# A change to a kernel

A Trainium2 kernel in Tile for eight cores. Each change is traced through the code before it is run; then its result is given, and at the end why.

## The inputs

From the reference program:

~~~python
D_MODEL = 1024
BATCH = 1
SEQ = 256
DEPTH = 1
CHUNK = 64
Q_BLOCK = 2 * CHUNK
HEAD_DIM = 64
CONV_CH = 256
CONV_W = 3
SB_HEADS = 6
FOX_HEADS = 6
SB_DIM = SB_HEADS * HEAD_DIM
FOX_DIM = FOX_HEADS * HEAD_DIM
D_MIX = CONV_CH + SB_DIM + FOX_DIM
D_IN = 3 * CONV_CH + 3 * SB_DIM + 3 * FOX_DIM + FOX_HEADS
N_MOD = 6
N_EXPERTS = 32
TOP_K = 4
D_EXPERT = D_MODEL
SWIGLU_ALPHA = 1.702
SWIGLU_LIMIT = 7.0
EPS = 1e-6
kernel_name = 'hybrid_conv_stickbreak_fox_moe_adaln'
_drawn_inputs = setup_float32
def setup_float32(seed: int = 0) -> dict:
    key = jax.random.key(0)
    ks = jax.random.split(key, 24)
    nrm = jax.random.normal
    f32 = jnp.float32
    L, D, E = DEPTH, D_MODEL, N_EXPERTS
    return {
        'x': nrm(ks[0], (BATCH, SEQ, D), f32),
        'c': nrm(ks[1], (BATCH, D), f32),
        'norm1_g': 1.0 + 0.05 * nrm(ks[2], (L, D), f32),
        'w_ada': 0.5 * D ** -0.5 * nrm(ks[3], (L, D, N_MOD * D), f32),
        'b_ada': 0.02 * nrm(ks[4], (L, N_MOD * D), f32),
        'w_in': D ** -0.5 * nrm(ks[5], (L, D, D_IN), f32),
        'conv_w': CONV_W ** -0.5 * nrm(ks[6], (L, CONV_W, CONV_CH), f32),
        'sb_q_g': 1.0 + 0.05 * nrm(ks[7], (L, HEAD_DIM), f32),
        'sb_k_g': 1.0 + 0.05 * nrm(ks[8], (L, HEAD_DIM), f32),
        'fox_q_g': 1.0 + 0.05 * nrm(ks[9], (L, HEAD_DIM), f32),
        'fox_k_g': 1.0 + 0.05 * nrm(ks[10], (L, HEAD_DIM), f32),
        'fox_f_b': 2.0 + 0.5 * nrm(ks[11], (L, FOX_HEADS), f32),
        'out_norm_g': 1.0 + 0.05 * nrm(ks[12], (L, D_MIX), f32),
        'w_out': D_MIX ** -0.5 * nrm(ks[13], (L, D_MIX, D), f32),
        'norm2_g': 1.0 + 0.05 * nrm(ks[14], (L, D), f32),
        'router_w': D ** -0.5 * nrm(ks[15], (L, D, E), f32),
        'router_b': 0.01 * nrm(ks[16], (L, E), f32),
        'w_mlp1': D ** -0.5 * nrm(ks[17], (L, E, D, 2 * D_EXPERT), f32),
        'b_mlp1': 0.01 * nrm(ks[18], (L, E, 2 * D_EXPERT), f32),
        'w_mlp2': D_EXPERT ** -0.5 * nrm(ks[19], (L, E, D_EXPERT, D), f32),
        'b_mlp2': 0.01 * nrm(ks[20], (L, E, D), f32),
    }
def setup_float32(seed=0):
    import zlib
    import numpy as np
    out = dict(_drawn_inputs(seed))
    spreads = {}
    factors = {'sb_q_g': 5.896,
     'sb_k_g': 6.644,
     'fox_q_g': 6.262,
     'fox_k_g': 5.046,
     'router_b': 3.484,
     'b_mlp1': 28.214,
     'b_mlp2': 34.867}
    for name, (base, spread) in spreads.items():
        noise = np.random.default_rng([zlib.crc32(name.encode()), seed]).standard_normal(out[name].shape)
        drawn = base * np.exp(spread * noise) if base else spread * noise
        out[name] = __import__('jax').numpy.asarray(drawn.astype(out[name].dtype))
    for name, factor in factors.items():
        out[name] = (out[name] * factor).astype(out[name].dtype)
    return out
def setup_inputs():
    return {k: jnp.asarray(v).astype(jnp.bfloat16) for k, v in setup_float32(0).items()}
~~~

## The kernel

This version passes the check below.

~~~python
from concourse import mybir
import concourse.bass as bass
from concourse import dve_ops
BF = mybir.dt.bfloat16
F32 = mybir.dt.float32
AF = mybir.ActivationFunctionType
OP = mybir.AluOpType
AX = mybir.AxisListType
def input_shard_spec():
    a = ("core_a", "core_b", "hbm")
    return {
        "w_mlp1": (None, a, None, None),
        "w_mlp2": (None, a, None, None),
        "b_mlp1": (None, a, None),
        "b_mlp2": (None, a, None),
        "w_out": (None, None, a),
        "w_ada": (None, None, a),
        "b_ada": (None, a),
        "router_w": (None, a, None),
    }
def kernel(tc, ins, outs):
    with tc.sbuf_pool(name="sb", bufs=1) as sb, tc.psum_pool(name="ps", bufs=1) as pp:
        with tc.manual_schedule(engines={mybir.EngineType.Pool}):
            _body(tc, ins, outs, sb, pp)
def _body(tc, ins, outs, sb, pp):
    nc = tc.nc
    PE, ACT, DVE, POOL, SP = nc.tensor, nc.scalar, nc.vector, nc.gpsimd, nc.sync
    pid = nc.partition_id()
    seq = [0]
    def T(shape, dt=BF, name=None, tag=None, bufs=None):
        seq[0] += 1
        kw = {}
        if tag is not None:
            kw["tag"] = tag
        if bufs is not None:
            kw["bufs"] = bufs
        return sb.tile(shape, dt, name=name or f"t{seq[0]}", **kw)
    def P(bank, dt=F32, name=None):
        seq[0] += 1
        return pp.tile([128, 512 if dt == F32 else 1024], dt, name=name or f"p{seq[0]}", tag=f"b{bank}")
    mm = lambda out, lhsT, rhs, start=False, stop=False: PE.matmul(out, lhsT, rhs, start=start, stop=stop, skip_group_check=True)
    w1, w2 = ins["w_mlp1"][0], ins["w_mlp2"][0]
    ACT.preload_act_table_set("natural_log_exp_and_others")
    ones = T([128, 256], name="ones")
    DVE.memset(ones[:], 1.0)
    ident = T([128, 128], name="ident")
    POOL.affine_select(ident[:], ones[:, 0:128], pattern=[[1, 128]], compare_op=OP.is_equal, fill=0.0, base=0, channel_multiplier=-1)
    flow = []
    def stream(out, in_, depth=4):
        d = SP.dma_start(out=out, in_=in_)
        if len(flow) >= depth:
            tc.add_manual_dep(d.ins, flow[-depth].ins.name, mybir.DependencyInfo(mybir.DependencyClass.Sync, mybir.DependencyReason.DATA), reason="bounded prefetch")
        flow.append(d)
    crow = T([8, 128], name="crow")
    SP.dma_start(out=crow[:], in_=ins["c"][0].rearrange("(k p) -> k p", p=128))
    vr = T([64, 128], name="vr")
    DVE.memset(vr[:], 0.0)
    wav = ins["w_ada"][0].rearrange("(k p) f -> p k f", p=128)
    bar = T([6, 128], name="bar")
    ACT.dma_start(out=bar[:], in_=ins["b_ada"][0].rearrange("(j p) -> j p", p=128))
    x = T([128, 2, 1024], name="x", tag="w2", bufs=8)
    xv = ins["x"][0].rearrange("(b p) d -> p b d", p=128)
    for b in range(2):
        stream(x[:, b, :], xv[:, b, :], 3)
    wada = []
    for h in range(2):
        t = T([128, 4, 768], name=f"wada{h}", tag="w1", bufs=8)
        for g in range(2):
            stream(t[:, 2 * g:2 * g + 2, :], wav[:, 4 * h + 2 * g:4 * h + 2 * g + 2, :], 3)
        wada.append(t)
    wint = T([128, 8, 390], name="win", tag="w1", bufs=8)
    is6 = SP.snap(pid // 6) if hasattr(SP, "snap") else pid // 6
    is7 = SP.snap(pid // 7) if hasattr(SP, "snap") else pid // 7
    wiv = ins["w_in"][0].rearrange("(k p) f -> p k f", p=128)
    offs = []
    for p in range(3):
        off = 768 + 384 * pid + 128 * p - is6 * (3072 - 128 * p) - 256 * is7
        offs.append(nc.s_assert_within(off, 0, 2944, skip_runtime_bounds_check_because="in range for every rank"))
    for h in range(2):
        for p in range(3):
            wd = 134 if p == 2 else 128
            stream(wint[:, 4 * h:4 * h + 4, 128 * p:128 * p + wd], wiv[:, 4 * h:4 * h + 4, bass.ds(offs[p], wd)])
    wo = T([128, 8, 128], name="wo", tag="w2", bufs=8)
    wov = ins["w_out"][0]
    stream(out=wo[0:64, 0:6, :], in_=wov[256:640, :].rearrange("(r p) d -> p r d", p=64))
    stream(out=wo[64:128, 0:6, :], in_=wov[640:1024, :].rearrange("(r p) d -> p r d", p=64))
    stream(out=wo[:, 6:8, :], in_=wov[0:256, :].rearrange("(r p) d -> p r d", p=128))
    identf = T([128, 128], F32, name="identf")
    DVE.tensor_copy(identf[:], ident[:])
    msk = T([128, 384], name="msk")
    DVE.memset(msk[:, 128:256], 1.0)
    for o in (0, 256):
        POOL.affine_select(msk[:, o:o + 128], ones[:, 0:128], pattern=[[1, 128]], compare_op=OP.is_gt, fill=0.0, base=0, channel_multiplier=-1)
    tri = msk[:, 0:128]
    mneg = T([128, 384], name="mneg")
    DVE.tensor_scalar(mneg[:], msk[:], -1e30, None, OP.mult)
    DVE.memset(mneg[:, 128:256], 0.0)
    ntri = T([128, 128], name="ntri")
    negones = T([128, 128], name="negones")
    DVE.memset(negones[:], -1.0)
    POOL.affine_select(ntri[:], negones[:], pattern=[[-1, 128]], compare_op=OP.is_gt, fill=0.0, base=0, channel_multiplier=1)
    trie = T([128, 128], name="trie")
    POOL.affine_select(trie[:], ones[:, 0:128], pattern=[[1, 128]], compare_op=OP.is_ge, fill=0.0, base=0, channel_multiplier=-1)
    blk = T([128, 128], name="blk")
    DVE.memset(blk[:], 0.0)
    DVE.memset(blk[0:64, 0:64], 1.0 / 64)
    DVE.memset(blk[64:128, 64:128], 1.0 / 64)
    iota1 = T([128, 256], name="iota1")
    POOL.iota(iota1[:], pattern=[[1, 256]], base=1, channel_multiplier=0, allow_small_or_imprecise_dtypes=True)
    eps = T([128, 1], F32, name="eps")
    DVE.memset(eps[:], 1e-6)
    onesf = T([128, 128], F32, name="onesf")
    DVE.memset(onesf[:], 1.0)
    POOL.dma_start(out=vr[0:8, :], in_=ins["norm1_g"][0].rearrange("(k p) -> k p", p=128))
    POOL.dma_start(out=vr[8:16, :], in_=ins["norm2_g"][0].rearrange("(k p) -> k p", p=128))
    og = ins["out_norm_g"][0]
    POOL.dma_start(out=vr[16:22, 0:64], in_=og[256:640].rearrange("(r i) -> r i", i=64))
    POOL.dma_start(out=vr[16:22, 64:128], in_=og[640:1024].rearrange("(r i) -> r i", i=64))
    POOL.dma_start(out=vr[22:24, :], in_=og[0:256].rearrange("(r i) -> r i", i=128))
    POOL.dma_start(out=vr[24:30, :], in_=ins["conv_w"][0].rearrange("w (h i) -> (w h) i", i=128))
    for j, n in enumerate(["sb_q_g", "sb_k_g", "fox_q_g", "fox_k_g"]):
        POOL.dma_start(out=vr[30 + j:31 + j, 0:64], in_=ins[n][:, :])
    payf = T([128, 48], F32, name="payf")
    DVE.memset(payf[:, 0:16], 0.0)
    sbuf = [T([128, 2, 256], name=f"st{i}") for i in range(4)]
    for t in sbuf:
        DVE.memset(t[:], 0.0)
    vz = T([128, 4, 128], name="vz")
    DVE.memset(vz[:], 0.0)
    m67 = T([128, 8], F32, name="m67")
    DVE.memset(m67[:], 0.0)
    DVE.memset(m67[:, 6:8], 1.0)
    modall = T([128, 8, 6], F32, name="modall")
    recf = T([128, 8, 48], F32, name="recf")
    rec = T([64, 8, 256], name="rec")
    yall = T([128, 8, 256], name="yall")
    all3 = T([128, 8, 66], F32, name="all3")
    xall = T([128, 8, 256], name="xall")
    rec4 = [T([128, 8, 128], name=f"rec4{b}") for b in range(2)]
    rec5 = [T([128, 8, 128], name=f"rec5{b}") for b in range(2)]
    w1t, w2t = {}, {}
    for e in range(4):
        for q in range(4):
            t = T([128, 8, 512], name=f"w1_{e}_{q}", tag="w1", bufs=8)
            src = w1[e, :, 512 * q:512 * q + 512].rearrange("(k p) f -> p k f", p=128)
            for g in range(4):
                stream(t[:, 2 * g:2 * g + 2, :], src[:, 2 * g:2 * g + 2, :])
            w1t[e, q] = t
        for q in range(4):
            t = T([128, 2, 1024], name=f"w2_{e}_{q}", tag="w2", bufs=8)
            src = w2[e, 256 * q:256 * q + 256, :].rearrange("(k p) f -> p k f", p=128)
            for g in range(2):
                stream(t[:, g, :], src[:, g, :])
            w2t[e, q] = t
    with tc.collective(replica_groups=[list(range(8))], sems=10,
                       shared_outs=[t[:] for t in (modall, recf, rec, yall, all3, xall, *rec4, *rec5)]) as cc:
        def allgather(i, dst, src):
            cc.remote_dma_broadcast_einops(dst[:], src[:], remote_sem=cc.sems[i], repeat="R p f -> S p R f")
            cc.wait_inc(cc.sems[i], 16, acquire=[dst[:]])
        def alltoall(i, dst, src):
            cc.remote_dma_broadcast_einops(dst[:], src[:], remote_sem=cc.sems[i], rearrange="R d S t -> S d R t")
            cc.wait_inc(cc.sems[i], 16, acquire=[dst[:]])
        ctp = P(0, BF)
        PE.transpose(ctp[:, 0:8], crow[:], ident[0:8, 0:8])
        cf = T([128, 8], F32)
        ce = T([128, 8], F32)
        sc = T([128, 8])
        ACT.activation(ce[:], ctp[:, 0:8], AF.Exp, scale=-1.0)
        DVE.tensor_copy(cf[:], ctp[:, 0:8])
        DVE.tensor_scalar(ce[:], ce[:], 1.0, None, OP.add)
        DVE.reciprocal(ce[:], ce[:])
        DVE.tensor_tensor(sc[:], cf[:], ce[:], OP.mult)
        mps = P(1)
        mm(mps[:, 0:6], bar[:], ident[0:6, 0:6], start=True)
        for k in range(8):
            for j in range(6):
                mm(mps[:, j:j + 1], wada[k // 4][:, k % 4, 128 * j:128 * j + 128], sc[:, k:k + 1], stop=(k == 7 and j == 5))
        mine = T([128, 6], F32)
        DVE.tensor_copy(mine[:], mps[:, 0:6])
        allgather(0, modall, mine)
        pay = T([64, 8, 256], name="pay", tag="o0")
        POOL.memset(pay[:, 6:8, :], 0.0)
        fbr = T([1, 8], name="fbr")
        POOL.dma_start(out=fbr[:, 0:6], in_=ins["fox_f_b"][:, :])
        b1r = T([32, 256], name="b1r")
        POOL.dma_start(out=b1r[:], in_=ins["b_mlp1"][0].rearrange("e (h f) -> (e h) f", f=256))
        b2r = T([4, 1024], name="b2r")
        POOL.dma_start(out=b2r[:], in_=ins["b_mlp2"][0])
        rwr = T([128, 32], name="rwr")
        POOL.dma_start(out=rwr[:], in_=ins["router_w"][0])
        rbr = T([1, 32], name="rbr")
        POOL.dma_start(out=rbr[:], in_=ins["router_b"][:, :])
        vtp = P(0, BF)
        PE.transpose(vtp[:, 0:64], vr[:], ident[0:64, 0:64])
        vt = T([128, 64], F32, name="vt")
        DVE.tensor_copy(vt[:], vtp[:, 0:64])
        btp = P(0, BF)
        PE.transpose(btp[:, 0:32], b1r[:, 0:256:2], ident[0:32, 0:32])
        PE.transpose(btp[:, 32:64], b1r[:, 1:256:2], ident[0:32, 0:32])
        bG = T([128, 32], F32, name="bG")
        bL1 = T([128, 32], F32, name="bL1")
        DVE.tensor_scalar(bG[:], btp[:, 0:32], 1.702, None, OP.mult)
        DVE.tensor_scalar(bL1[:], btp[:, 32:64], 1.0, None, OP.add)
        gains = T([64, 2], F32, name="gains")
        DVE.scalar_tensor_tensor(gains[:, 0:1], vt[0:64, 30:31], 0.125, vt[0:64, 31:32], OP.mult, OP.mult)
        DVE.scalar_tensor_tensor(gains[:, 1:2], vt[0:64, 32:33], 0.125, vt[0:64, 33:34], OP.mult, OP.mult)
        junk = T([128, 1024], name="junk", tag="X", bufs=2)
        ssq = T([128, 2], F32)
        for b in range(2):
            ACT.activation(junk[:], x[:, b, :], AF.Square, accum_out=ssq[:, b:b + 1])
        rin = T([128, 2], F32)
        ACT.activation(rin[:], ssq[:], AF.Ln, scale=1.0 / 1024, bias=eps[:])
        ACT.activation(rin[:], rin[:], AF.Exp, scale=-0.5)
        xn = T([128, 2, 1024], name="xn", tag="aT0")
        for b in range(2):
            DVE.tensor_scalar(xn[:, b, :], x[:, b, :], rin[:, b:b + 1], None, OP.mult)
        xtp = [P(2, BF), P(3, BF)]
        for k in range(8):
            for b in range(2):
                PE.transpose(xtp[k // 4][:, (k % 4) * 256 + b * 128:(k % 4) * 256 + b * 128 + 128], xn[:, b, 128 * k:128 * k + 128], ident[:])
        xs = T([128, 2, 128], name="xs")
        DVE.tensor_copy(xs[:], x[:, :, bass.ds(pid * 128, 128)])
        xsp = P(0, BF)
        for b in range(2):
            PE.transpose(xsp[:, b * 128:b * 128 + 128], xs[:, b, :], ident[:])
        xsT = T([128, 256], name="xsT")
        DVE.tensor_copy(xsT[:], xsp[:, 0:256])
        mods = modall[:].rearrange("p r j -> p (r j)")
        A1 = T([128, 8], F32)
        DVE.scalar_tensor_tensor(A1[:], mods[:, 8:16], 1.0, vt[:, 0:8], OP.add, OP.mult)
        hT = T([128, 8, 256], name="hT", tag="aT1")
        for k in range(8):
            src = xtp[k // 4][:, (k % 4) * 256:(k % 4) * 256 + 256]
            if k % 2 == 0:
                ACT.activation(hT[:, k, :], src, AF.Identity, scale=A1[:, k:k + 1], bias=mods[:, k:k + 1])
            else:
                DVE.tensor_scalar(hT[:, k, :], src, A1[:, k:k + 1], mods[:, k:k + 1], OP.mult, OP.add)
        own = T([128, 6], F32, name="own")
        DVE.tensor_copy(own[:], mods.rearrange("p (j s) -> p j s", j=6)[:, :, bass.ds(pid, 1)].rearrange("p j s -> p (j s)"))
        n2 = T([128, 1], F32)
        DVE.tensor_copy(n2[:], vt[:, 8:16][:, bass.ds(pid, 1)])
        A2 = T([128, 1], F32)
        DVE.scalar_tensor_tensor(A2[:], own[:, 4:5], 1.0, n2[:], OP.add, OP.mult)
        wog = T([128, 8, 128], name="wog", tag="wog")
        for r in range(8):
            POOL.tensor_scalar(wog[:, r, :], wo[:, r, :], vt[:, 16 + r:17 + r], None, OP.mult)
        rw = T([128, 32], F32)
        DVE.tensor_copy(rw[:], rwr[:])
        rwa = T([128, 32], F32)
        DVE.tensor_scalar(rwa[:], rw[:], A2[:], None, OP.mult)
        rb8 = T([1, 32], F32)
        DVE.tensor_scalar(rb8[:], rbr[:], 0.125, None, OP.mult)
        sh2b = T([128, 128], F32)
        DVE.tensor_scalar(sh2b[:], onesf[:], own[:, 3:4], None, OP.mult)
        dg2 = T([128, 128], F32)
        DVE.tensor_scalar(dg2[:], identf[:], own[:, 5:6], None, OP.mult)
        pj = [P(4), P(5), P(6)]
        flp = P(7)
        for b in range(2):
            mm(flp[:, 8 * b:8 * b + 6], ones[0:1, 0:128], fbr[:, 0:6], start=(b == 0))
        for k in range(8):
            for b in range(2):
                mm(flp[:, 8 * b:8 * b + 6], hT[:, k, 128 * b:128 * b + 128], wint[:, k, 384:390], stop=False)
            for p in range(3):
                mm(pj[p][:, 0:256], wint[:, k, 128 * p:128 * p + 128], hT[:, k, :], start=(k == 0), stop=(k == 7))
        mm(flp[:, 16:48], sh2b[:], rw[:])
        mm(flp[:, 16:48], onesf[0:1, :], rb8[:], stop=True)
        DVE.tensor_copy(payf[:, 16:48], flp[:, 16:48])
        DVE.tensor_copy(payf[:, 0:16].rearrange("p (b h) -> p b h", b=2)[:, :, 0:6], flp[:, 0:16].rearrange("p (b h) -> p b h", b=2)[:, :, 0:6])
        for p in range(3):
            ACT.activation(pay[:, 2 * p, :], pj[p][0:64, 0:256], AF.Copy)
            DVE.tensor_copy(pay[:, 2 * p + 1, :], pj[p][64:128, 0:256])
        allgather(6, recf, payf)
        alltoall(1, rec, pay)
        aT = [T([128, 8, 256], name=f"aT{i}", tag=f"aT{i}") for i in range(2)]
        for t in aT:
            POOL.memset(t[:], 0.0)
        oh2 = T([128, 4, 1024], name="oh2")
        POOL.memset(oh2[:], 0.0)
        cw = T([128, 3], F32)
        hsel = pid // 7
        DVE.tensor_copy(cw[:], vt[:, 24:30].rearrange("p (w h) -> p w h", h=2)[:, :, bass.ds(hsel, 1)].rearrange("p w h -> p (w h)"))
        m1 = T([128, 1], F32)
        DVE.tensor_copy(m1[:], m67[:, bass.ds(pid, 1)])
        DVE.tensor_scalar(cw[:], cw[:], m1[:], None, OP.mult)
        ccs = T([128, 256], F32, tag="S0")
        ACT.activation(ccs[:], pj[1][:, 0:256], AF.Copy)
        vcv = T([128, 258], F32)
        DVE.memset(vcv[:, 0:2], 0.0)
        DVE.tensor_tensor(vcv[:, 2:258], ccs[:], pj[2][:, 0:256], OP.mult)
        cv = T([128, 256], F32, tag="S1")
        DVE.tensor_scalar(cv[:], vcv[:, 2:258], cw[:, 2:3], None, OP.mult)
        DVE.scalar_tensor_tensor(cv[:], vcv[:, 1:257], cw[:, 1:2], cv[:], OP.mult, OP.add)
        DVE.scalar_tensor_tensor(cv[:], vcv[:, 0:256], cw[:, 0:1], cv[:], OP.mult, OP.add)
        convm = T([128, 256], name="convm")
        DVE.tensor_tensor(convm[:], cv[:], pj[0][:, 0:256], OP.mult)
        csum = T([128, 32], F32, name="csum")
        DVE.tensor_reduce(csum[:], recf[:, :, 16:48].rearrange("p r f -> p f r"), AX.X, OP.add)
        fu = T([128, 2], F32)
        DVE.tensor_scalar(fu[:], recf[:, 5, 0:16].rearrange("p (b h) -> p b h", b=2)[:, :, bass.ds(pid, 1)].rearrange("p b h -> p (b h)"), -1.0, None, OP.mult)
        fa = T([128, 2], F32)
        ACT.activation(fa[:], fu[:], AF.Abs)
        ACT.activation(fa[:], fa[:], AF.Exp, scale=-1.0)
        ACT.activation(fa[:], fa[:], AF.Ln, bias=onesf[:, 0:1])
        DVE.scalar_tensor_tensor(fa[:], fu[:], 0.0, fa[:], OP.max, OP.add)
        fhi = T([128, 2])
        flo = T([128, 2])
        DVE.tensor_copy(fhi[:], fa[:])
        DVE.tensor_tensor(flo[:], fa[:], fhi[:], OP.subtract)
        fhf = T([128, 2], F32)
        flf = T([128, 2], F32)
        DVE.tensor_copy(fhf[:], fhi[:])
        DVE.tensor_copy(flf[:], flo[:])
        fb4 = T([128, 4, 128], name="fb4", tag="S2")
        for b in range(2):
            DVE.tensor_scalar(fb4[:, 2 * b, :], ones[:, 0:128], fhf[:, b:b + 1], None, OP.mult)
            DVE.tensor_scalar(fb4[:, 2 * b + 1, :], ones[:, 0:128], flf[:, b:b + 1], None, OP.mult)
        sq = T([128, 512], name="sq")
        DVE.tensor_tensor(sq[0:64, :], rec[:, 0:2, :].rearrange("p r t -> p (r t)"), rec[:, 0:2, :].rearrange("p r t -> p (r t)"), OP.mult)
        DVE.tensor_tensor(sq[64:128, :], rec[:, 3:5, :].rearrange("p r t -> p (r t)"), rec[:, 3:5, :].rearrange("p r t -> p (r t)"), OP.mult)
        msp = P(0)
        mm(msp[:, :], blk[:], sq[:], start=True, stop=True)
        vtp2 = P(1, BF)
        for i, s in enumerate((2, 5)):
            for b in range(2):
                PE.transpose(vtp2[:, i * 128 + b * 64:i * 128 + b * 64 + 64], rec[:, s, b * 128:b * 128 + 128], ident[0:64, 0:64])
        lnm = T([128, 512], F32)
        ACT.activation(lnm[:], msp[:, :], AF.Ln, bias=eps[:])
        rst = [T([64, 512], F32), T([64, 512], F32)]
        ACT.activation(rst[0][:], lnm[0:64, :], AF.Exp, scale=-0.5)
        ACT.activation(rst[1][:], lnm[64:128, :], AF.Exp, scale=-0.5)
        qk = []
        for i, s in enumerate((0, 3)):
            q = T([64, 256])
            k = T([64, 256])
            DVE.tensor_tensor(k[:], rec[:, s + 1, :], rst[i][:, 256:512], OP.mult)
            DVE.scalar_tensor_tensor(q[:], rec[:, s, :], gains[:, i:i + 1], rst[i][:, 0:256], OP.mult, OP.mult)
            qk.append((q, k))
        for i in range(2):
            DVE.tensor_copy(vz[:, 2 * i:2 * i + 2, 64 * i:64 * i + 64], vtp2[:, i * 128:i * 128 + 128].rearrange("p (b d) -> p b d", b=2))
        q, k = qk[0]
        zp = P(2)
        mm(zp[:, 0:256], k[:, 0:128], q[:], start=True)
        mm(zp[:, 256:384], k[:, 128:256], q[:, 128:256])
        q, k = qk[1]
        fp = P(3)
        mm(fp[:, 0:384], ident[:], mneg[:], start=True)
        mm(fp[:, 0:128], q[:, 0:128], k[:, 0:128])
        mm(fp[:, 128:384], q[:, 128:256], k[:])
        for i in range(2):
            mm(fp[:, 0:128], fb4[:, i, :], trie[:])
            mm(fp[:, 128:256], fb4[:, i, :], trie[:])
            mm(fp[:, 256:384], fb4[:, i, :], ones[:, 0:128])
            mm(fp[:, 256:384], fb4[:, 2 + i, :], trie[:], stop=(i == 1))
        sa = T([128, 384], F32, tag="o1")
        ACT.activation(sa[:], zp[:, 0:384], AF.Abs)
        ACT.activation(sa[:], sa[:], AF.Exp, scale=-1.0)
        ACT.activation(sa[:], sa[:], AF.Ln, bias=onesf[:, 0:1])
        sp = T([128, 384], F32, tag="o2")
        DVE.scalar_tensor_tensor(sp[:], zp[:, 0:384], 0.0, sa[:], OP.max, OP.add)
        spm = T([128, 384])
        DVE.tensor_tensor(spm[:], sp[:], msk[:], OP.mult)
        mm(zp[:, 0:256], ntri[:], spm[:, 0:256])
        mm(zp[:, 128:256], negones[:], spm[:, 256:384])
        mm(zp[:, 256:384], ntri[:], spm[:, 256:384], stop=True)
        nmx = T([128, 2], F32)
        DVE.tensor_reduce(nmx[:, 0:1], fp[:, 0:128], AX.X, OP.max, negate=True)
        DVE.tensor_reduce(nmx[:, 1:2], fp[:, 128:384], AX.X, OP.max, negate=True)
        pr = T([128, 384])
        sm = T([128, 2], F32)
        ACT.activation(pr[:, 0:128], fp[:, 0:128], AF.Exp, bias=nmx[:, 0:1], accum_out=sm[:, 0:1])
        ACT.activation(pr[:, 128:384], fp[:, 128:384], AF.Exp, bias=nmx[:, 1:2], accum_out=sm[:, 1:2])
        DVE.reciprocal(sm[:], sm[:])
        DVE.tensor_scalar(pr[:, 0:128], pr[:, 0:128], sm[:, 0:1], None, OP.mult)
        DVE.tensor_scalar(pr[:, 128:384], pr[:, 128:384], sm[:, 1:2], None, OP.mult)
        lw = T([128, 384], F32, tag="o3")
        DVE.tensor_tensor(lw[:], zp[:, 0:384], sp[:], OP.subtract)
        wt = T([128, 384])
        ACT.activation(wt[:], lw[:], AF.Exp)
        DVE.tensor_tensor(wt[:], wt[:], msk[:], OP.mult)
        prp = P(1, BF)
        PE.transpose(prp[:, 0:128], pr[:, 0:128], ident[:])
        PE.transpose(prp[:, 128:256], pr[:, 128:256], ident[:])
        PE.transpose(prp[:, 256:384], pr[:, 256:384], ident[:])
        prT = T([128, 384])
        DVE.tensor_copy(prT[:], prp[:, 0:384])
        yp = P(0)
        mm(yp[:, 0:256], ident[:], convm[:], start=True)
        mm(yp[:, 0:256], vz[:, 2, :], prT[:, 0:256])
        mm(yp[:, 128:256], vz[:, 3, :], prT[:, 256:384])
        mm(yp[:, 0:256], vz[:, 0, :], wt[:, 0:256])
        mm(yp[:, 128:256], vz[:, 1, :], wt[:, 256:384], stop=True)
        ysq = T([128, 256], tag="S3")
        ACT.activation(ysq[:], yp[:, 0:256], AF.Square)
        ymp = P(3)
        mm(ymp[:, 0:256], blk[:], ysq[:], start=True, stop=True)
        yrs = T([128, 256], F32)
        ACT.activation(yrs[:], ymp[:, 0:256], AF.Ln, bias=eps[:])
        yrb = T([128, 256], F32, tag="S0")
        ACT.activation(yrb[:], yrs[:], AF.Exp, scale=-0.5)
        ypay = T([128, 256], name="ypay")
        DVE.tensor_tensor(ypay[:], yp[:, 0:256], yrb[:], OP.mult)
        allgather(2, yall, ypay)
        op_ = P(4)
        for r in range(8):
            mm(op_[:, 0:256], wog[:, r, :], yall[:, r, :], start=(r == 0), stop=(r == 7))
        x2T = T([128, 256], F32, name="x2T")
        DVE.scalar_tensor_tensor(x2T[:], op_[:, 0:256], own[:, 2:3], xsT[:], OP.mult, OP.add)
        sqT = T([128, 256], tag="S3")
        ACT.activation(sqT[:], x2T[:], AF.Square)
        rlp = P(7)
        for b in range(2):
            mm(rlp[:, b * 33:b * 33 + 32], x2T[:, b * 128:b * 128 + 128], rwa[:], start=(b == 0))
        for b in range(2):
            mm(rlp[:, b * 33 + 32:b * 33 + 33], sqT[:, b * 128:b * 128 + 128], ones[:, 0:1], stop=(b == 1))
        pay3 = T([128, 66], F32, name="pay3")
        DVE.tensor_copy(pay3[:], rlp[:, 0:66])
        allgather(3, all3, pay3)
        x2a = T([128, 256], name="x2a")
        ACT.activation(x2a[:], x2T[:], AF.Copy, scale=A2[:])
        xap = P(6, BF)
        for b in range(2):
            PE.transpose(xap[:, b * 128:b * 128 + 128], x2a[:, b * 128:b * 128 + 128], ident[:])
        payx = T([128, 256], name="payx")
        ACT.activation(payx[:], xap[:, 0:256], AF.Copy)
        allgather(7, xall, payx)
        xp = P(5)
        for b in range(2):
            PE.transpose(xp[:, b * 128:b * 128 + 128], x2T[:, b * 128:b * 128 + 128], identf[:])
        x2 = T([128, 256], F32, name="x2")
        DVE.tensor_copy(x2[:], xp[:, 0:256])
        g2p = P(4)
        mm(g2p[:, 0:128], onesf[:], dg2[:], start=True, stop=True)
        g2b = T([128, 128], F32, name="g2b")
        DVE.tensor_copy(g2b[:], g2p[:, 0:128])
        rs = T([128, 66], F32, name="rs")
        DVE.tensor_reduce(rs[:], all3[:].rearrange("p r f -> p f r"), AX.X, OP.add)
        rinv = T([128, 2], F32, name="rinv")
        ACT.activation(rinv[:], rs[:, 32:66:33], AF.Ln, scale=1.0 / 1024, bias=eps[:])
        ACT.activation(rinv[:], rinv[:], AF.Exp, scale=-0.5)
        lg = T([128, 2, 32], F32, name="lg")
        t8 = T([128, 2, 8], F32)
        rep = T([128, 2, 32], F32)
        mk = T([128, 2, 32], F32, name="mk")
        gt = T([128, 2, 32], F32, name="gt")
        nm = T([128, 2], F32)
        for b in range(2):
            DVE.scalar_tensor_tensor(lg[:, b, :], rs[:, b * 33:b * 33 + 32], rinv[:, b:b + 1], csum[:], OP.mult, OP.add)
            DVE.max(t8[:, b, :], lg[:, b, :])
            DVE.tensor_scalar(nm[:, b:b + 1], t8[:, b, 0:1], -1.0, None, OP.mult)
        DVE.memset(t8[:, :, 4:8], 3e38)
        for b in range(2):
            DVE.match_replace(rep[:, b, :], t8[:, b, :], lg[:, b, :], -3e38)
        DVE.tensor_scalar(mk[:], rep[:], -3e38, None, OP.is_equal)
        m4 = T([128, 2, 4], BF)
        DVE.tensor_copy(m4[:], mk[:, :, bass.ds(pid * 4, 4)])
        cps = P(4)
        mm(cps[0:1, 0:4], ones[:, 0:1], m4[:, 0, :], start=True)
        mm(cps[0:1, 0:4], ones[:, 0:1], m4[:, 1, :], stop=True)
        cnt = T([1, 4], F32)
        cnt2 = T([1, 4], F32)
        cnti = T([1, 8], mybir.dt.int32)
        DVE.tensor_scalar(cnt[:], cps[0:1, 0:4], 32.0, None, OP.max)
        DVE.tensor_copy(cnti[:, 0:4], cnt[:])
        DVE.tensor_scalar(cnt2[:], cnt[:], 128.5, 511.0, OP.is_gt, OP.mult)
        DVE.tensor_scalar(cnt2[:], cnt2[:], 1.0, None, OP.add)
        DVE.tensor_copy(cnti[:, 4:8], cnt2[:])
        for b in range(2):
            last = ACT.activation(gt[:, b, :], lg[:, b, :], AF.Exp, bias=nm[:, b:b + 1])
        pre = ACT.preload_act_table_set("silu_and_others")
        tc.add_manual_dep(pre.ins, last.ins.name, mybir.DependencyInfo(mybir.DependencyClass.NoSync, mybir.DependencyReason.DATA), reason="table order")
        DVE.tensor_tensor(gt[:], gt[:], mk[:], OP.mult)
        gs = T([128, 2], F32)
        DVE.tensor_reduce(gs[:], gt[:], AX.X, OP.add)
        DVE.reciprocal(gs[:], gs[:])
        g4 = T([128, 2, 4], F32)
        for b in range(2):
            DVE.tensor_scalar(g4[:, b, :], gt[:, b, bass.ds(pid * 4, 4)], gs[:, b:b + 1], None, OP.mult)
        g4b = T([128, 2, 4])
        DVE.tensor_copy(g4b[:], g4[:])
        posp = P(5)
        mm(posp[:, 0:4], tri, m4[:, 0, :], start=True)
        mm(posp[:, 4:8], tri, m4[:, 1, :])
        mm(posp[:, 4:8], ones[:, 0:128], m4[:, 0, :], stop=True)
        pm = T([128, 8], F32, name="pm")
        DVE.scalar_tensor_tensor(pm[:], posp[:, 0:8], 1.0, m4[:].rearrange("p b e -> p (b e)"), OP.add, OP.mult)
        gTp = P(6, BF)
        for b in range(2):
            PE.transpose(gTp[0:4, b * 128:b * 128 + 128], g4b[:, b, :], ident[:])
        gT = T([4, 256], name="gT")
        DVE.tensor_copy(gT[:], gTp[0:4, 0:256])
        S = [T([128, 2, 256], name=f"S{e}", tag=f"S{e}") for e in range(4)]
        o = [T([128, 1024], name=f"o{e}", tag=f"o{e}") for e in range(4)]
        with tc.manual_schedule(engines={mybir.EngineType.PE, mybir.EngineType.Activation, mybir.EngineType.DVE, mybir.EngineType.Pool}):
            _moe(locals())
def _tail_half(L, b, yb):
    nc, T, P, mm, cc, ident, g2b, x2, rec4, rec5, outs = (L[k] for k in ("nc", "T", "P", "mm", "cc", "ident", "g2b", "x2", "rec4", "rec5", "outs"))
    pay4 = T([128, 8, 128], name=f"pay4{b}", tag=f"pf{b}")
    nc.scalar.activation(pay4[:, 0:4, :].rearrange("p s i -> p (s i)"), yb[2 * b][:, :], AF.Copy)
    nc.vector.tensor_copy(pay4[:, 4:8, :].rearrange("p s i -> p (s i)"), yb[2 * b + 1][:, :])
    cc.remote_dma_broadcast_einops(rec4[b][:], pay4[:], remote_sem=cc.sems[4 + b], rearrange="R d S t -> S d R t")
def _finish_half(L, b):
    nc, T, P, mm, cc, ident, g2b, x2, rec4, rec5, outs = (L[k] for k in ("nc", "T", "P", "mm", "cc", "ident", "g2b", "x2", "rec4", "rec5", "outs"))
    cc.wait_inc(cc.sems[4 + b], 16, acquire=[rec4[b][:]])
    fin = P(4 + b)
    for r in range(8):
        mm(fin[:, 0:128], ident[:], rec4[b][:, r, :], start=(r == 0), stop=(r == 7))
    fo = T([128, 128], F32)
    pay5 = T([128, 128], name=f"pay5{b}")
    nc.vector.tensor_tensor(fo[:], fin[:, 0:128], g2b[:], OP.mult)
    nc.vector.tensor_tensor(pay5[:], fo[:], x2[:, b * 128:b * 128 + 128], OP.add)
    cc.remote_dma_broadcast_einops(rec5[b][:], pay5[:], remote_sem=cc.sems[8 + b], repeat="R p f -> S p R f")
def _store_half(L, b):
    nc, cc, rec5, outs = (L[k] for k in ("nc", "cc", "rec5", "outs"))
    cc.wait_inc(cc.sems[8 + b], 16, acquire=[rec5[b][:]])
    eng = nc.sync if b == 0 else nc.scalar
    eng.dma_start(out=outs[0][0][128 * b:128 * b + 128, :], in_=rec5[b][:].rearrange("p r i -> p (r i)"))
def _moe(L):
    nc, P, T, mm, ident, mods = (L[k] for k in ("nc", "P", "T", "mm", "ident", "mods"))
    PE, ACT, DVE, POOL = nc.tensor, nc.scalar, nc.vector, nc.gpsimd
    pm, g4, rinv, iota1, xall, aT, S, o, oh2, sbuf = (L[k] for k in ("pm", "g4", "rinv", "iota1", "xall", "aT", "S", "o", "oh2", "sbuf"))
    bG, bL1, w1t, w2t, cnti, gT, b2r = (L[k] for k in ("bG", "bL1", "w1t", "w2t", "cnti", "gT", "b2r"))
    regs, rzero = {}, {}
    ENG = {PE: mybir.EngineType.PE, DVE: mybir.EngineType.DVE, ACT: mybir.EngineType.Activation}
    why = "counts are clamped when they are made"
    def load_n(e):
        for eng in (DVE, PE, ACT):
            n = nc.values_load(cnti[0:1, e:e + 1], engines=(ENG[eng],), min_val=32, max_val=256, skip_runtime_bounds_check_because=why)
            rn = eng.shape_register(2 * e)
            eng.move_shape([rn], [[(1, n)]])
            regs[eng, e, 0] = rn
            if eng is DVE:
                rzero[e] = eng.shape_register(8 + e)
                eng.move_shape([rzero[e]], [[(0, n)]])
    def load_w(e):
        for eng in (DVE, PE, ACT):
            w = nc.values_load(cnti[0:1, 4 + e:5 + e], engines=(ENG[eng],), min_val=1, max_val=512, skip_runtime_bounds_check_because=why)
            rw = eng.shape_register(2 * e + 1)
            eng.move_shape([rw], [[(1, w)]])
            regs[eng, e, 1] = rw
    def dyn(ap, eng, e, i=0):
        return ap.shape_from_register(regs[eng, e, i])
    Xs = {}
    def sel(e):
        t = T([128, 2, 256], name=f"sel{e}", tag="sel", bufs=2)
        g = T([128, 2, 256], name=f"selg{e}", tag="selg", bufs=2)
        for b in range(2):
            p = pm[:, b * 4 + e:b * 4 + e + 1]
            DVE.tensor_scalar(dyn(t[:, b, :], DVE, e), dyn(iota1[:], DVE, e), p, rinv[:, b:b + 1], OP.is_equal, OP.mult)
        for b in range(2):
            p = pm[:, b * 4 + e:b * 4 + e + 1]
            POOL.tensor_scalar(g[:, b, :], iota1[:], p, g4[:, b, e:e + 1], OP.is_equal, OP.mult)
        return t, g
    def gather(e, t, k, bank):
        if e not in Xs:
            Xs[e] = T([128, 8, 256], name=f"X{e}", tag="X", bufs=2)
        X = Xs[e]
        xps = P(bank)
        for b in range(2):
            mm(dyn(xps[:, 0:256], PE, e), xall[:, k, b * 128:b * 128 + 128], dyn(t[:, b, :], PE, e), start=(b == 0), stop=(b == 1))
        if e == 0 and k % 2:
            DVE.tensor_scalar(dyn(X[:, k, :], DVE, e), dyn(xps[:, 0:256], DVE, e), mods[:, 24 + k:25 + k], None, OP.add)
        else:
            ACT.activation(dyn(X[:, k, :], ACT, e), dyn(xps[:, 0:256], ACT, e), AF.Identity, bias=mods[:, 24 + k:25 + k])
    def strans(e, g):
        stp = P(4, BF)
        for c in range(2):
            for b in range(2):
                PE.transpose(stp[:, c * 256 + b * 128:c * 256 + b * 128 + 128], g[:, b, c * 128:c * 128 + 128], ident[:])
        DVE.tensor_copy(S[e][:].rearrange("p c t -> p (c t)"), stp[:, 0:512])
    def layer1(e, hook):
        a, X = aT[e % 2], Xs[e]
        for h in range(8):
            w = w1t[e, h // 2]
            hp = P(h % 4)
            for k in range(8):
                for z in range(2):
                    c0 = (h % 2) * 256 + z
                    mm(dyn(hp[:, z * 256:z * 256 + 256], PE, e), w[:, k, c0:c0 + 255:2], dyn(X[:, k, :], PE, e), start=(k == 0 and z == 0), stop=(k == 7 and z == 1))
            i = e * 8 + h
            s, t1 = sbuf[h % 4][:, 0, :], sbuf[h % 4][:, 1, :]
            ACT.activation(dyn(s, ACT, e), dyn(hp[:, 0:256], ACT, e), AF.Silu, scale=1.702, bias=bG[:, i:i + 1])
            DVE.custom_op(dve_ops.TENSOR_ADD_SAT, out=dyn(t1, DVE, e), in0=dyn(hp[:, 256:512], DVE, e), in1=bL1[:, i:i + 1].to_broadcast([128, 256]).shape_from_register(rzero[e]), s0=8.0, s1=-6.0)
            DVE.tensor_scalar(dyn(s, DVE, e), dyn(s, DVE, e), 7 * 1.702 / (1 + 2.718281828459045 ** (-7 * 1.702)), 1.0 / 1.702, OP.min, OP.mult)
            DVE.custom_op(dve_ops.TENSOR_MUL_SAT, out=dyn(a[:, h, :], DVE, e), in0=dyn(t1, DVE, e), in1=dyn(s, DVE, e), s0=3.3e38, s1=-3.3e38)
            hook(h)
    def layer2(e):
        a = aT[e % 2]
        ob = [P(4), P(5), P(6), P(7)]
        for k in range(8):
            if k == 3 and e < 2:
                load_n(e + 2)
                load_w(e + 2)
            w = w2t[e, k // 2]
            for d in range(2):
                mm(ob[d][:, :], a[:, k, 0:128], w[:, k % 2, d * 512:d * 512 + 512], start=(k == 0), stop=(k == 7))
            for d in range(2):
                mm(dyn(ob[2 + d][:, :], PE, e, 1), a[:, k, 128:256], dyn(w[:, k % 2, d * 512:d * 512 + 512], PE, e, 1), start=(k == 0), stop=(k == 7))
        ACT.activation(dyn(oh2[:, e, 0:512], ACT, e, 1), dyn(ob[2][:, :], ACT, e, 1), AF.Copy)
        DVE.tensor_copy(dyn(oh2[:, e, 512:1024], DVE, e, 1), dyn(ob[3][:, :], DVE, e, 1))
        ACT.activation(o[e][:, 0:512], ob[0][:, :], AF.Copy)
        DVE.tensor_copy(o[e][:, 512:1024], ob[1][:, :])
    def combine(e, yb, bs=(0, 1)):
        for b in bs:
            for d in range(2):
                mm(yb[2 * b + d][:, :], S[e][:, 0, b * 128:b * 128 + 128], o[e][:, d * 512:d * 512 + 512])
                mm(dyn(yb[2 * b + d][:, :], PE, e, 1), S[e][:, 1, b * 128:b * 128 + 128], dyn(oh2[:, e, d * 512:d * 512 + 512], PE, e, 1), stop=(e == 3))
    load_n(0)
    sels = {0: sel(0)}
    for k in range(8):
        gather(0, sels[0][0], k, 4 + k % 4)
    for e in range(4):
        def hook(h):
            if e == 0 and h == 0:
                load_n(1)
            if e == 0 and h in (2, 3):
                load_w(h - 2)
            if e < 3 and h == 1:
                sels[e + 1] = sel(e + 1)
            if h == 4:
                strans(e, sels[e][1])
            if e < 3 and h >= 3:
                for k in range(*((0, 2), (2, 4), (4, 6), (6, 7), (7, 8))[h - 3]):
                    gather(e + 1, sels[e + 1][0], k, (5, 6, 7)[k % 3])
        layer1(e, hook)
        if e == 3:
            yb = [P(0), P(1), P(2), P(3)]
            for b in range(2):
                for d in range(2):
                    mm(yb[2 * b + d][:, :], gT[:, b * 128:b * 128 + 128], b2r[:, d * 512:d * 512 + 512], start=True)
            for i in range(3):
                combine(i, yb)
        layer2(e)
    for b in range(2):
        combine(3, yb, (b,))
        _tail_half(L, b, yb)
    for b in range(2):
        _finish_half(L, b)
    for b in range(2):
        _store_half(L, b)
~~~

## The check

Each version is built for the chip and then run in the instruction-level simulator with its race detector on. The run must end, and the outputs must be finite and agree with the reference within bounds. A version can fail by a data race, a semaphore race, a deadlock, NaN or inf, wrong values, a read of memory that it has not written, or a refusal by the build. The simulator fills memory that was never written with NaN and refuses most reads of bytes that still belong to an earlier tile. Tile gives a tile its slot at its first write; tiles of one tag take their slots in the order in which the code first writes them, while other ready work may be reordered; a deadlock over slots is found when the kernel is built. The race detector takes semaphore waits and drains, with what follows from them, as order. Queue order serves between TensorE's matmuls and transposes, except in the row-tile case below; on another engine it does not order a compute instruction's write after an earlier compute instruction's read, whatever the distance. It also counts as data races, when nothing orders them, two engines on one PSUM bank and 32-partition quadrant, reads included; two matmuls from different row tiles of one tiling mode into one bank and quadrant; and two Pool instructions in which different Q7 cores both read or both write the same 16 partitions, the cores being counted from each operand's start partition. A wait on an engine's compute instruction covers its earlier compute instructions. Most reads of SBUF or PSUM bytes last written under another tensor's name are refused, padding included.

## Change 1, to the kernel above

~~~diff
--- before.py
+++ after.py
@@ -52,7 +52,7 @@
             tc.add_manual_dep(d.ins, flow[-depth].ins.name, mybir.DependencyInfo(mybir.DependencyClass.Sync, mybir.DependencyReason.DATA), reason="bounded prefetch")
         flow.append(d)
     crow = T([8, 128], name="crow")
-    SP.dma_start(out=crow[:], in_=ins["c"][0].rearrange("(k p) -> k p", p=128))
+    ACT.dma_start(out=crow[:], in_=ins["c"][0].rearrange("(k p) -> k p", p=128))
     vr = T([64, 128], name="vr")
     DVE.memset(vr[:], 0.0)
     wav = ins["w_ada"][0].rearrange("(k p) f -> p k f", p=128)
@@ -82,9 +82,9 @@
             stream(wint[:, 4 * h:4 * h + 4, 128 * p:128 * p + wd], wiv[:, 4 * h:4 * h + 4, bass.ds(offs[p], wd)])
     wo = T([128, 8, 128], name="wo", tag="w2", bufs=8)
     wov = ins["w_out"][0]
-    stream(out=wo[0:64, 0:6, :], in_=wov[256:640, :].rearrange("(r p) d -> p r d", p=64))
-    stream(out=wo[64:128, 0:6, :], in_=wov[640:1024, :].rearrange("(r p) d -> p r d", p=64))
-    stream(out=wo[:, 6:8, :], in_=wov[0:256, :].rearrange("(r p) d -> p r d", p=128))
+    stream(wo[0:64, 0:6, :], depth=6, in_=wov[256:640, :].rearrange("(r p) d -> p r d", p=64))
+    stream(wo[64:128, 0:6, :], depth=6, in_=wov[640:1024, :].rearrange("(r p) d -> p r d", p=64))
+    stream(wo[:, 6:8, :], depth=6, in_=wov[0:256, :].rearrange("(r p) d -> p r d", p=128))
     identf = T([128, 128], F32, name="identf")
     DVE.tensor_copy(identf[:], ident[:])
     msk = T([128, 384], name="msk")
@@ -502,7 +502,7 @@
 def _finish_half(L, b):
     nc, T, P, mm, cc, ident, g2b, x2, rec4, rec5, outs = (L[k] for k in ("nc", "T", "P", "mm", "cc", "ident", "g2b", "x2", "rec4", "rec5", "outs"))
     cc.wait_inc(cc.sems[4 + b], 16, acquire=[rec4[b][:]])
-    fin = P(4 + b)
+    fin = P(b)
     for r in range(8):
         mm(fin[:, 0:128], ident[:], rec4[b][:, r, :], start=(r == 0), stop=(r == 7))
     fo = T([128, 128], F32)
@@ -586,7 +586,7 @@
             hook(h)
     def layer2(e):
         a = aT[e % 2]
-        ob = [P(4), P(5), P(6), P(7)]
+        ob = [P(4), P(5), P(6), P(7)] if e < 3 else [P(0), P(1), P(2), P(3)]
         for k in range(8):
             if k == 3 and e < 2:
                 load_n(e + 2)
@@ -605,31 +605,33 @@
             for d in range(2):
                 mm(yb[2 * b + d][:, :], S[e][:, 0, b * 128:b * 128 + 128], o[e][:, d * 512:d * 512 + 512])
                 mm(dyn(yb[2 * b + d][:, :], PE, e, 1), S[e][:, 1, b * 128:b * 128 + 128], dyn(oh2[:, e, d * 512:d * 512 + 512], PE, e, 1), stop=(e == 3))
+    yb = []
     load_n(0)
     sels = {0: sel(0)}
     for k in range(8):
         gather(0, sels[0][0], k, 4 + k % 4)
     for e in range(4):
         def hook(h):
+            if e == 3 and h == 1:
+                yb.extend([P(4), P(5), P(6), P(7)])
+                for b in range(2):
+                    for d in range(2):
+                        mm(yb[2 * b + d][:, :], gT[:, b * 128:b * 128 + 128], b2r[:, d * 512:d * 512 + 512], start=True)
+            if e == 3 and h >= 2:
+                b = h % 2
+                combine((h - 2) // 2, yb, (b,))
             if e == 0 and h == 0:
                 load_n(1)
             if e == 0 and h in (2, 3):
                 load_w(h - 2)
             if e < 3 and h == 1:
                 sels[e + 1] = sel(e + 1)
-            if h == 4:
+            if h == (4 if e < 3 else 0):
                 strans(e, sels[e][1])
             if e < 3 and h >= 3:
                 for k in range(*((0, 2), (2, 4), (4, 6), (6, 7), (7, 8))[h - 3]):
                     gather(e + 1, sels[e + 1][0], k, (5, 6, 7)[k % 3])
         layer1(e, hook)
-        if e == 3:
-            yb = [P(0), P(1), P(2), P(3)]
-            for b in range(2):
-                for d in range(2):
-                    mm(yb[2 * b + d][:, :], gT[:, b * 128:b * 128 + 128], b2r[:, d * 512:d * 512 + 512], start=True)
-            for i in range(3):
-                combine(i, yb)
         layer2(e)
     for b in range(2):
         combine(3, yb, (b,))
~~~

### Trace

1. The diff, in order.
 - The load of `crow` moves from `SP.dma_start` to `ACT.dma_start`.
 - The three `stream` calls for `wo` (tag `w2`) get `depth=6` and pass `in_` by keyword.
 - `_finish_half` takes `fin = P(b)` in place of `P(4 + b)`, so banks 0 and 1.
 - `layer2(3)` puts `ob` in banks 0 to 3; experts 0 to 2 stay in 4 to 7.
 - `yb = []` is made before the loop.
 - In `hook` for e=3, h=1 takes banks 4 to 7 for `yb` and issues the `b2r` matmuls; h=2 to 7 issue `combine` for experts 0 to 2.
 - `strans(3)` moves from h=4 to h=0.
 - The old `if e == 3` block before `layer2` goes.

2. `crow`. Is an ACT-issued load legal, and is its reader ordered? The transfer is plain, DRAM to SBUF, bf16 to bf16, with no cast or accumulate. The Trainium skill's DMA page places plain transfers on SP or ACT and has both run on the same 16 engines. The reader is `PE.transpose(ctp[:, 0:8], crow[:], ident[0:8, 0:8])`, a tracked read of the same tile, so Tile gives it the DMA's semaphore wait. On ACT the neighbours are the table preload and the `bar` load, which touch other bytes. Closed.

3. `stream(wo[0:64, 0:6, :], depth=6, in_=...)` against `def stream(out, in_, depth=4)`: `out` is bound by position, the others by name, so the call is valid Python. The entries of `flow` before `wo` are 2 for `x`, 4 for `wada` and 6 for `wint`, 12 in all. The first `wo` load depends on `flow[-6]`, index 6; the second on index 7; the third on index 8. All are earlier loads, so no cycle appears. Was the dependency of depth 4 protecting data? Its reason is "bounded prefetch", and the targets are different tiles: the `wint` loads fill `wint`, while `wo` is its own tile of tag `w2`. The three writes cover partitions 0–63 and 64–127 for r 0–5, then r 6–7, without overlap. The next stream, for `w1_0_0`, depends on index 11, an earlier load. Tag `w2` has 8 slots and is first written in the order `x`, `wo`, then `w2_0_0`, as before. Nothing is lost but a throttle.

4. Names. `hook` assigns `b` in its own scope, both as loop variable and as `h % 2`; `yb` is only mutated through `extend`, so it stays the list of `_moe`. `e` is read at call time, inside the trip of the loop. After the loop `combine(3, yb, (b,))` and `_tail_half(L, b, yb)` get the four-element list.

5. Bank 4 around e=3. By hand, the tiles of tag `b4` from `layer2(2)` on are `ob[0]` of expert 2, `stp` of `strans(3)` at h=0, then `yb[0]` at h=1. Could PE stall for ever? `stp` needs the copy `ACT.activation(o[e][:, 0:512], ob[0][:, :], AF.Copy)` of expert 2, which stands on ACT before every instruction of `layer1(3)`. `yb[0]` needs `DVE.tensor_copy(S[e]..., stp[:, 0:512])`, which `strans` issued in hook(0), after DVE's work of h=0. That DVE work needs only the matmuls of h=0 and ACT's Silu of h=0, all earlier. Every wait points backwards in the written order, which the manual schedule fixes for these four engines. No cycle.

6. `strans(3)` at h=0 reads `sels[3][1]`. It was made by `sel(3)` in hook(1) of e=2, on Pool, from `pm` and `g4` made before `_moe`. All 256 columns are written without `dyn`, so no unwritten bytes are read. Its output `S3` is next read by `combine(3)`, after `layer2(3)`; no other tile of tag `S3` comes after it.

7. Banks 5 to 7 at h=1. The earlier holders are `gather(3, ...)` tiles in `layer1(2)`, then `ob[1..3]` of expert 2. Their readers are the ACT and DVE copies to `o[2]` and `oh2[:, 2]`, again before `layer1(3)`. The e=3 hook calls no `gather`, since that is under `e < 3`. So `yb` holds 4 to 7 alone from h=1 to the tail, and `layer1(3)` rotates `P(h % 4)` through 0 to 3 alone.

8. Accumulation into `yb`. The h=1 matmuls have `start=True`, one per bank, each 512 columns wide over 128 partitions, so each clears its own bank and writes all of it. First trips: h=2 is `combine(0, yb, (0,))`, h=3 `combine(0, yb, (1,))`. Middle: h=4 and 5 give expert 1. Last: h=6 and 7 give expert 2. `combine(3)` follows after the loop. Each (expert, b) occurs once. The `layer1` matmuls between them have `start=True` only in banks 0 to 3, and the PSUM page of the Trainium skill confines a clear to the output's bank on trn2. The partial sums survive, and the order of terms in each element is unchanged.

9. Operands of the early combines. `o[2]` and `oh2[:, 2]` are written after `layer2(2)`, before h=6 of e=3; `S[2]` at h=4 of e=2. Is `regs[PE, 2, 1]` loaded? `load_w(2)` ran in `layer2(0)` at k=3, and 0 and 1 ran in hook(2) and hook(3) of e=0. Registers `2 * e + 1` are distinct. A width of 1 reads one column of `oh2`, which the copy of the same width wrote, over a Pool memset.

10. `layer2(3)` in banks 0 to 3. Their last holders are `hp` of h=4, 5, 6, 7. Readers are the Silu and `TENSOR_ADD_SAT` of each h, issued before `layer2`. At k=0 the write of `ob[3]` in bank 3 waits for h=7's two readers, which depend only on earlier work. A width of 1 still has `start=(k == 0)` and the readers use the same width. No other tile takes banks 0 to 3 until `fin`.

11. Tail collisions. ACT and DVE evacuate `ob` in banks 0 to 3 while PE runs `combine(3)` in 4 and 5; then `_tail_half(0)` reads 4 and 5 while PE writes 6 and 7. Banks differ throughout. `fin = P(0)` and `P(1)` follow `ob[0]` and `ob[1]` of expert 3, whose readers, the copies to `o[3]`, precede `combine(3)`'s use of them. The collective waits are untouched, as is `acquire=[rec4[b][:]]`.

12. Row tiles: the `gT` matmuls have K=4 and the combines K=128. They share a bank with a full-array matmul, so the modes differ; the detector counts only different row tiles of one mode. Both also start at partition 0.

13. Weighing. No fault was found; SBUF use does not grow. The riskiest new access is the `b2r` matmul into bank 4 at h=1, straight behind the `strans(3)` transposes; the DVE copy issued in hook(0) closes it, being the release that PE waits for. The forecast is a pass, with some doubt left for builder behaviour around the looser load dependency.

Verdict before the run: it passes the check (chance of passing: 91 in 100).

### Result

The version passed the check.

## Why change 1 passed

A near version deadlocked:

~~~text
concourse.bass_interp.DeadlockException: Deadlock detected!
Tile p289_1873 (needed by I-1874, InstMatmult from kernel.py::569) is waiting for a slot of tag 'b4' of pool 'ps' (bufs=1); all of that tag's slots are held by p282_1790.
If the tiles on a line above must be live at the same time, raise bufs= for their tag or give some of them another tag.
Core 0, ins I-1875, InstMatmult from kernel.py::569 deadlocked waiting for instruction I-1874, InstMatmult from kernel.py::569 to start in instruction I-1875
Core 0, ins I-1876, InstMatmult from kernel.py::569 deadlocked waiting for instruction I-1875, InstMatmult from kernel.py::569 to start in instruction I-1876
[cut]
~~~

From that version to this one:

~~~diff
--- before.py
+++ after.py
@@ -627,5 +627,5 @@
             if e < 3 and h == 1:
                 sels[e + 1] = sel(e + 1)
-            if h == 4:
+            if h == (4 if e < 3 else 0):
                 strans(e, sels[e][1])
             if e < 3 and h >= 3:
~~~

The easiest place to break is bank 4. Tag `b4` has one slot (`bufs=1`), and in e=3 two tiles want it: `stp = P(4, BF)` in `strans(3)`, and `yb[0]`, taken at h=1 and held until `_tail_half` reads it. `if h == (4 if e < 3 else 0):` puts `strans(3)` first. Its only reader, the `DVE.tensor_copy(S[e]...` from `stp`, is issued in hook(0), so the slot can be released before the h=1 matmuls with `b2r` claim it.

The near version differs only in that line: `if h == 4:`. There the tile numbers fit: `p282_1790` is `yb[0]`, made at h=1 after the h=1 `hp`; `yb[1]` to `yb[3]` and the `hp` of h=2, 3 and 4 follow, and `p289_1873` is the `stp` of h=4. The blocked `InstMatmult` is then the first transpose, and I-1875 and I-1876 queue behind it. `yb[0]` cannot go free, because `combine(2)` at h=6, `combine(3)` and the `_tail_half` copy stand later in the written order, behind the transposes. PE is manually scheduled, so nothing can pass them.

The rule comes from the message: the waiting tile needs a slot whose holder must still be used after it. Tile found this while building. The remaining bank moves meet no such pair.

The trace in hindsight. One detail is false, without effect on the forecast: step 11 has ACT evacuating `ob` while PE runs `combine(3)`, but the first matmul of `combine(3)` reads `o[3][:, 0:512]`, which ACT's last copy writes, so only DVE's copies can still overlap it. Step 13's "straight behind" holds for bank 4 alone: on PE the 16 `hp` matmuls of h=1 stand between. Step 5 decided it: it lists the tiles of tag `b4` as `ob[0]` of expert 2, `stp` at h=0, `yb[0]` at h=1, and shows each wait pointing back. Steps 7, 8 and 10 recount correctly: `yb` in 4 to 7, `layer1(3)` in 0 to 3, each expert and half once. Step 3's indices 6, 7, 8 and 11 also hold. The pass settles, in the simulator, step 13's doubt about the looser load dependency. Chip behaviour is not run.

To carry over. When a change makes an accumulator hold a single-slot PSUM tag through a manually scheduled loop, list every other tile of that tag in written order and check that each one's last reader is issued before the accumulator's first write, or that it is claimed after the accumulator's last reader.
